# Expert weight streaming in the MoE stage: one DMA per weight matrix for a pair of experts

A Trainium2 kernel in raw Bass, reviewed for correctness before it was run.

## The reference

~~~python
import math
import jax, jax.numpy as jnp
from jax import lax
import numpy as np
D_MODEL = 1024
BATCH = 1
SEQ = 256
DEPTH = 1
DEC_BATCH = 1
DEC_SEQ = 64
PAST_LEN = 256
CHUNK = 64
Q_BLOCK = 128
A_HEADS = 8
A_DH = 64
A_DV = 2 * A_DH
B_HEADS = 16
B_DH = 64
ROPE_THETA = 500000.0
ROPE_DIMS = A_DH // 4
N_GROUPS = 4
EXP_PER_GROUP = 8
N_EXPERTS = N_GROUPS * EXP_PER_GROUP
TOP_K = 2
D_EXPERT = 256
EPS = 1e-6
NEG_INF = -1e30
A_QW = 2 * A_HEADS * A_DH
A_KW = 2 * A_HEADS * A_DH
A_VW = A_HEADS * A_DV
B_W = B_HEADS * B_DH
IN_COLS = A_QW + A_KW + A_VW + 3 * B_W + 2 * D_MODEL
kernel_name = 'hybrid_diffattn_stickbreak_hmoe_stream_step'
def _rmsnorm(x, g):
    xf = x.astype(jnp.float32)
    y = xf * lax.rsqrt(jnp.mean(xf * xf, axis=-1, keepdims=True) + EPS)
    return (y * g.astype(jnp.float32)).astype(x.dtype)
def _partial_rope(x, pos):
    half = ROPE_DIMS // 2
    inv_freq = jnp.exp(-math.log(ROPE_THETA) * 2.0 * jnp.arange(half, dtype=jnp.float32) / ROPE_DIMS)
    ang = pos.astype(jnp.float32)[:, None] * inv_freq[None, :]
    cos = jnp.cos(ang)[None, :, None, :]
    sin = jnp.sin(ang)[None, :, None, :]
    xf = x.astype(jnp.float32)
    x1 = xf[..., :half]
    x2 = xf[..., half:ROPE_DIMS]
    out = jnp.concatenate([x1 * cos - x2 * sin, x2 * cos + x1 * sin, xf[..., ROPE_DIMS:]], axis=-1)
    return out.astype(x.dtype)
def _diff_attention(q, k, v, q_off, lam, lam_init, subln_g):
    bsz, tq = q.shape[0], q.shape[1]
    tk = k.shape[1]
    qb = Q_BLOCK if tq % Q_BLOCK == 0 else tq
    qf = q.astype(jnp.float32) * (1.0 / math.sqrt(A_DH))
    kf = k.astype(jnp.float32)
    vf = v.astype(jnp.float32)
    outs = []
    for j in range(tq // qb):
        t0 = q_off + j * qb
        kend = min(tk, ((t0 + qb - 1) // CHUNK + 1) * CHUNK)
        s = jnp.einsum('bqhd,bkhd->bhqk', qf[:, j * qb:(j + 1) * qb], kf[:, :kend])
        qpos = t0 + jnp.arange(qb)
        kpos = jnp.arange(kend)
        mask = (kpos[None, :] // CHUNK) <= (qpos[:, None] // CHUNK)
        p = jax.nn.softmax(jnp.where(mask, s, NEG_INF), axis=-1)
        p = p.reshape(bsz, A_HEADS, 2, qb, kend)
        a = p[:, :, 0] - lam * p[:, :, 1]
        outs.append(jnp.einsum('bhqk,bkhd->bqhd', a, vf[:, :kend]))
    o = jnp.concatenate(outs, axis=1)
    return _rmsnorm(o, subln_g) * (1.0 - lam_init)
def _stick_breaking(q, k, v, q_off):
    tq = q.shape[1]
    tk = k.shape[1]
    qb = Q_BLOCK if tq % Q_BLOCK == 0 else tq
    qf = q.astype(jnp.float32) * (1.0 / math.sqrt(B_DH))
    kf = k.astype(jnp.float32)
    vf = v.astype(jnp.float32)
    outs = []
    for j in range(tq // qb):
        t0 = q_off + j * qb
        kend = max(1, min(tk, t0 + qb - 1))
        z = jnp.einsum('bqhd,bkhd->bhqk', qf[:, j * qb:(j + 1) * qb], kf[:, :kend])
        qpos = t0 + jnp.arange(qb)
        kpos = jnp.arange(kend)
        mask = kpos[None, :] < qpos[:, None]
        log_beta = jax.nn.log_sigmoid(z)
        log_rest = jnp.where(mask, jax.nn.log_sigmoid(-z), 0.0)
        after = lax.cumsum(log_rest, axis=3, reverse=True) - log_rest
        w = jnp.where(mask, jnp.exp(log_beta + after), 0.0)
        outs.append(jnp.einsum('bhqk,bkhd->bqhd', w, vf[:, :kend]))
    return jnp.concatenate(outs, axis=1)
def _hier_moe(h, w_rg, b_rg, w_re, b_re, w1, w3, w2):
    bsz, t, d = h.shape
    hf = h.reshape(bsz * t, d)
    n = hf.shape[0]
    rows = jnp.arange(n)
    pg = jax.nn.softmax((hf @ w_rg + b_rg).astype(jnp.float32), axis=-1)
    g_sel = jnp.argmax(pg, axis=-1)
    pg_sel = pg[rows, g_sel][:, None]
    le = (hf @ w_re + b_re).astype(jnp.float32).reshape(n, N_GROUPS, EXP_PER_GROUP)
    pe = jax.nn.softmax(le[rows, g_sel], axis=-1)
    top_w, top_i = lax.top_k(pe, TOP_K)
    top_w = top_w / jnp.sum(top_w, axis=-1, keepdims=True) * pg_sel
    eid = g_sel[:, None] * EXP_PER_GROUP + top_i
    gate = jnp.sum(jax.nn.one_hot(eid, N_EXPERTS, dtype=jnp.float32) * top_w[..., None], axis=1)
    hid = jax.nn.silu(jnp.einsum('nd,edf->nef', hf, w1)) * jnp.einsum('nd,edf->nef', hf, w3)
    hid = hid * gate[..., None].astype(hid.dtype)
    y = jnp.einsum('nef,efd->nd', hid, w2)
    return y.reshape(bsz, t, d)
def _layer(x, c, past, lam_init, norm1_g, norm2_g, w_ada, b_ada, w_in, a_qnorm_g, a_knorm_g,
           a_lam_q1, a_lam_k1, a_lam_q2, a_lam_k2, a_subln_g, w_oa, w_ob, w_out,
           w_rg, b_rg, w_re, b_re, w1, w3, w2):
    bsz, t, _ = x.shape
    q_off = 0 if past is None else past[0].shape[1]
    pos = q_off + jnp.arange(t)
    mod = jax.nn.silu(c) @ w_ada + b_ada
    sh1, sc1, g1, sh2, sc2, g2 = [m[:, None, :] for m in jnp.split(mod, 6, axis=-1)]
    h = _rmsnorm(x, norm1_g) * (1.0 + sc1) + sh1
    proj = h @ w_in
    o1 = A_QW
    o2 = o1 + A_KW
    o3 = o2 + A_VW
    o4 = o3 + B_W
    o5 = o4 + B_W
    o6 = o5 + B_W
    o7 = o6 + D_MODEL
    qa = proj[..., :o1].reshape(bsz, t, 2 * A_HEADS, A_DH)
    ka = proj[..., o1:o2].reshape(bsz, t, 2 * A_HEADS, A_DH)
    va = proj[..., o2:o3].reshape(bsz, t, A_HEADS, A_DV)
    qs = proj[..., o3:o4].reshape(bsz, t, B_HEADS, B_DH)
    ks = proj[..., o4:o5].reshape(bsz, t, B_HEADS, B_DH)
    vs = proj[..., o5:o6].reshape(bsz, t, B_HEADS, B_DH)
    gate_a = jax.nn.sigmoid(proj[..., o6:o7])
    gate_b = jax.nn.sigmoid(proj[..., o7:])
    qa = _partial_rope(_rmsnorm(qa, a_qnorm_g), pos)
    ka = _partial_rope(_rmsnorm(ka, a_knorm_g), pos)
    if past is None:
        ka_all, va_all, ks_all, vs_all = ka, va, ks, vs
    else:
        ka_all = jnp.concatenate([past[0].astype(ka.dtype), ka], axis=1)
        va_all = jnp.concatenate([past[1].astype(va.dtype), va], axis=1)
        ks_all = jnp.concatenate([past[2].astype(ks.dtype), ks], axis=1)
        vs_all = jnp.concatenate([past[3].astype(vs.dtype), vs], axis=1)
    lam = (jnp.exp(jnp.sum(a_lam_q1.astype(jnp.float32) * a_lam_k1.astype(jnp.float32)))
           - jnp.exp(jnp.sum(a_lam_q2.astype(jnp.float32) * a_lam_k2.astype(jnp.float32))) + lam_init)
    oa = _diff_attention(qa, ka_all, va_all, q_off, lam, lam_init, a_subln_g).astype(x.dtype)
    ob = _stick_breaking(qs, ks_all, vs_all, q_off).astype(x.dtype)
    mix = gate_a * (oa.reshape(bsz, t, A_VW) @ w_oa) + gate_b * (ob.reshape(bsz, t, B_W) @ w_ob)
    x = x + g1 * (mix @ w_out)
    h2 = _rmsnorm(x, norm2_g) * (1.0 + sc2) + sh2
    x = x + g2 * _hier_moe(h2, w_rg, b_rg, w_re, b_re, w1, w3, w2)
    return x, (ka, va, ks, vs)
def setup_inputs(seed: int = 0) -> dict:
    key = jax.random.key(seed)
    ks = jax.random.split(key, 32)
    f32 = jnp.float32
    def nrm(k, shape, scale):
        return jax.random.normal(k, shape, dtype=f32) * scale
    D = D_MODEL
    return {
        'x_prompt': nrm(ks[0], (BATCH, SEQ, D), 1.0),
        'x_sample': nrm(ks[1], (DEC_BATCH, DEC_SEQ, D), 1.0),
        'cache_a_k': nrm(ks[2], (DEPTH, DEC_BATCH, PAST_LEN, 2 * A_HEADS, A_DH), 1.0),
        'cache_a_v': nrm(ks[3], (DEPTH, DEC_BATCH, PAST_LEN, A_HEADS, A_DV), 1.0),
        'cache_b_k': nrm(ks[4], (DEPTH, DEC_BATCH, PAST_LEN, B_HEADS, B_DH), 1.0),
        'cache_b_v': nrm(ks[5], (DEPTH, DEC_BATCH, PAST_LEN, B_HEADS, B_DH), 1.0),
        'c_prompt': nrm(ks[6], (BATCH, D), 1.0),
        'c_sample': nrm(ks[7], (DEC_BATCH, D), 1.0),
        'norm1_g': 1.0 + nrm(ks[8], (DEPTH, D), 0.02),
        'norm2_g': 1.0 + nrm(ks[9], (DEPTH, D), 0.02),
        'w_ada': nrm(ks[10], (DEPTH, D, 6 * D), 0.5 * D ** -0.5),
        'b_ada': nrm(ks[11], (DEPTH, 6 * D), 0.02),
        'w_in': nrm(ks[12], (DEPTH, D, IN_COLS), D ** -0.5),
        'a_qnorm_g': 1.0 + nrm(ks[13], (DEPTH, A_DH), 0.02),
        'a_knorm_g': 1.0 + nrm(ks[14], (DEPTH, A_DH), 0.02),
        'a_lam_q1': nrm(ks[15], (DEPTH, A_DH), 0.1),
        'a_lam_k1': nrm(ks[16], (DEPTH, A_DH), 0.1),
        'a_lam_q2': nrm(ks[17], (DEPTH, A_DH), 0.1),
        'a_lam_k2': nrm(ks[18], (DEPTH, A_DH), 0.1),
        'a_subln_g': 1.0 + nrm(ks[19], (DEPTH, A_DV), 0.02),
        'w_oa': nrm(ks[20], (DEPTH, A_VW, D), A_VW ** -0.5),
        'w_ob': nrm(ks[21], (DEPTH, B_W, D), B_W ** -0.5),
        'w_out': nrm(ks[22], (DEPTH, D, D), D ** -0.5),
        'w_rg': nrm(ks[23], (DEPTH, D, N_GROUPS), D ** -0.5),
        'b_rg': nrm(ks[24], (DEPTH, N_GROUPS), 0.01),
        'w_re': nrm(ks[25], (DEPTH, D, N_EXPERTS), D ** -0.5),
        'b_re': nrm(ks[26], (DEPTH, N_EXPERTS), 0.01),
        'w1': nrm(ks[27], (DEPTH, N_EXPERTS, D, D_EXPERT), D ** -0.5),
        'w3': nrm(ks[28], (DEPTH, N_EXPERTS, D, D_EXPERT), D ** -0.5),
        'w2': nrm(ks[29], (DEPTH, N_EXPERTS, D_EXPERT, D), D_EXPERT ** -0.5),
    }
def reference(x_prompt, x_sample, cache_a_k, cache_a_v, cache_b_k, cache_b_v, c_prompt, c_sample,
              norm1_g, norm2_g, w_ada, b_ada, w_in, a_qnorm_g, a_knorm_g, a_lam_q1, a_lam_k1,
              a_lam_q2, a_lam_k2, a_subln_g, w_oa, w_ob, w_out, w_rg, b_rg, w_re, b_re, w1, w3, w2):
    xp = x_prompt
    xs = x_sample
    rows_p = ([], [], [], [])
    rows_s = ([], [], [], [])
    for l in range(DEPTH):
        lam_init = 0.8 - 0.6 * math.exp(-0.3 * l)
        params = (norm1_g[l], norm2_g[l], w_ada[l], b_ada[l], w_in[l], a_qnorm_g[l], a_knorm_g[l],
                  a_lam_q1[l], a_lam_k1[l], a_lam_q2[l], a_lam_k2[l], a_subln_g[l], w_oa[l], w_ob[l],
                  w_out[l], w_rg[l], b_rg[l], w_re[l], b_re[l], w1[l], w3[l], w2[l])
        xp, new_p = _layer(xp, c_prompt, None, lam_init, *params)
        past = (cache_a_k[l], cache_a_v[l], cache_b_k[l], cache_b_v[l])
        xs, new_s = _layer(xs, c_sample, past, lam_init, *params)
        for lst, r in zip(rows_p, new_p):
            lst.append(r)
        for lst, r in zip(rows_s, new_s):
            lst.append(r)
    return (xp, xs,
            jnp.stack(rows_p[0]), jnp.stack(rows_p[1]), jnp.stack(rows_p[2]), jnp.stack(rows_p[3]),
            jnp.stack(rows_s[0]), jnp.stack(rows_s[1]), jnp.stack(rows_s[2]), jnp.stack(rows_s[3]))
_drawn_inputs = setup_inputs
def setup_inputs(seed=0):
    import zlib
    import numpy as np
    out = dict(_drawn_inputs(seed))
    spreads = {}
    factors = {'cache_b_k': 7.11,
     'cache_b_v': 3.284,
     'norm1_g': 3.039,
     'norm2_g': 6.121,
     'a_qnorm_g': 8.0,
     'a_knorm_g': 2.926,
     'a_lam_q1': 7.977,
     'a_lam_k1': 8.0,
     'a_lam_q2': 8.0,
     'a_lam_k2': 8.0,
     'a_subln_g': 8.0,
     'b_rg': 8.0,
     'b_re': 8.0,
     'cache_a_k': 8.0,
     'cache_a_v': 8.0}
    for name, (base, spread) in spreads.items():
        noise = np.random.default_rng([zlib.crc32(name.encode()), seed]).standard_normal(out[name].shape)
        drawn = base * np.exp(spread * noise) if base else spread * noise
        out[name] = __import__('jax').numpy.asarray(drawn.astype(out[name].dtype))
    for name, factor in factors.items():
        out[name] = (out[name] * factor).astype(out[name].dtype)
    return out
~~~

## The kernel before

This version passed the check below.

Parts that the change does not touch are left out, as marked.

~~~python
from contextlib import ExitStack
import numpy as np
import concourse.bass as bass
from concourse import mybir
P = 128
D = 1024
KD = D // P
SEQ, DEC, PAST = 256, 64, 256
TOK = SEQ + DEC
TILES = 3
PADDED = TILES * P
A_HEADS, B_PAIRS = 8, 8
GROUPS, PER_GROUP = 4, 8
EXPERTS = GROUPS * PER_GROUP
PAIRS = EXPERTS // 2
RING = 3
FE = 256
SLOTS = 64
MAX_ROUNDS = TOK // SLOTS
EPS = 1e-6
ADA_GROUP = (0, 0, 0, 1, 1, 1, 2, 3)
NEG = -1e30
NO_ROW = 1 << 16
LAM_INIT = 0.2
ADA_COLS = 256
UNIT = 3 * P
MIX_COLS = 256
ALU = mybir.AluOpType
ACT = mybir.ActivationFunctionType
AX = mybir.AxisListType.X
# ... lines 31 to 34 left out
C_ID, C_TRI, C_LT, C_ROPEC, C_ROPES = 0, 128, 256, 384, 432
C_THR, C_W4, C_W8, C_ALL = 480, 485, 489, 497
L_SLOT, L_FOLD, L_ROW, L_ALL = 0, 128, 164, 176
# ... lines 38 to 60 left out
SEQUENCES = ((0, slice(0, SEQ)), (1, slice(SEQ, TOK)))
PADDED_SEQUENCES = ((0, slice(0, SEQ)), (1, slice(SEQ, PADDED)))
def rows_of(t):
    return P if t < 2 else DEC
def build(nc, t_in, t_out):
    g = t_in
    ctx = ExitStack()
    with ctx:
        def sem(name):
            return ctx.enter_context(nc.semaphore(name))
        top = nc.sbuf_base
        end = top + nc.sbuf_bytes_remaining
        def place(name, shape, dt, at):
            assert at + 4 * int(np.prod(shape[1:])) <= end, name
            return nc.alloc_sbuf_tensor_at(name, shape, dt, offset=at)
        cursor = [(top + 31) // 32 * 32]
        def take(name, shape, dt=F32):
            at = cursor[0]
            cursor[0] += (4 * int(np.prod(shape[1:])) + 31) // 32 * 32
            return place(name, shape, dt, at)
        cst = take("cst", [P, C_ALL])
        ident = cst[:, C_ID:C_ID + P]
        tri_neg = cst[:, C_TRI:C_TRI + P]
        before = cst[:, C_LT:C_LT + P]
        ones = take("ones", [P, P])
        ones_neg = take("ones_neg", [P, P])
        eps = take("eps", [P, 1])
        lam_at = cursor[0]
        lam_rows = take("lam_rows", [P, 4, 64])
        lam_prod = take("lam_prod", [P, 2, 64])
        lam_sum = take("lam_sum", [P, 2])
        lam_exp = take("lam_exp", [P, 2])
        neg_lam = take("neg_lam", [P, 1])
        gqk = take("gqk", [P, 4, 64])
        vec_rows = take("vec_rows", [80, P])
        vec_cols = take("vec_cols", [P, 80])
        c_cols = take("c_cols", [P, KD, 32])
        c_sig = take("c_sig", [80, P])
        lam_end = cursor[0]
        subln = take("subln", [P, 1])
        mod = take("mod", [P, 48, 2])
        gain1 = take("gain1", [P, KD, 2])
        stat = take("stat", [P, 3])
        stat_ln = take("stat_ln", [P, 3])
        rstd = take("rstd", [P, 3])
        rw_at = cursor[0]
        rw = take("rw", [P, KD, 64])
        rb = take("rb", [P, 1])
        cursor[0] = max(cursor[0], rw_at + 4 * 2 * TILES * 3 * EXPERTS)
        x_sb = take("x_sb", [P, TILES, D])
        xnT = take("xnT", [P, KD, PADDED])
        hT_hi = take("hT_hi", [P, KD, PADDED], F32R)
        hT_lo = take("hT_lo", [P, KD, PADDED], F32R)
        oT_hi = take("oT_hi", [P, KD, TOK], F32R)
        oT_lo = take("oT_lo", [P, KD, TOK], F32R)
        hT_at = cursor[0] - 4 * (2 * KD * PADDED + 2 * KD * TOK)
        raw_at = cursor[0]
        raw = [take(f"raw{j}", [P, KD, UNIT]) for j in range(2)]
        split_at = cursor[0]
        w_hi = [take(f"w_hi{j}", [P, KD, UNIT], F32R) for j in range(2)]
        w_lo = [take(f"w_lo{j}", [P, KD, UNIT], F32R) for j in range(2)]
        attn_at = cursor[0]
        stage = [take(f"stage{j}", [P, TILES, UNIT]) for j in range(2)]
        a_kc = [take(f"a_kc{j}", [P, 2, P]) for j in range(2)]
        a_vc = [take(f"a_vc{j}", [P, 2, P]) for j in range(2)]
        qkT = take("qkT", [P, 1024])
        sq = take("sq", [P, TILES, 256])
        ss = take("ss", [P, 12])
        ss_ln = take("ss_ln", [P, 12])
        rs = take("rs", [P, 12])
        rope_x = take("rope_x", [P, TILES, 4, 16])
        rope_y = take("rope_y", [P, TILES, 4, 16])
        probs = [take(f"probs{m}", [P, 704]) for m in range(2)]
        amap = take("amap", [P, 768])
        aT = take("aT", [P, 768])
        v_keep = [take(f"v_keep{j}", [P, TILES, P]) for j in range(2)]
        a_mx = take("a_mx", [P, 2, 3])
        a_nmx = take("a_nmx", [P, 2, 3])
        a_sum = take("a_sum", [P, 2, 3])
        a_rec = take("a_rec", [P, 2, 3])
        osq = take("osq", [P, TILES, P])
        o_ss = take("o_ss", [P, 3])
        o_ln = take("o_ln", [P, 3])
        o_rs = take("o_rs", [P, 3])
        o_n = take("o_n", [P, TILES, P])
        a_end = cursor[0]
        ada_at = [hT_at + 8 * D * k for k in range(5)] + [(end - 24 * D) // 32 * 32 + 8 * D * k for k in range(3)]
        ada_first = [place(f"ada_first{k}", [P, 2 * D], F32, ada_at[k]) for k in range(KD)]
        first_rows = place("first_rows", [P, D // 2], F32, ada_at[4] + 8 * D)
        assert ada_at[4] + 8 * D + 2 * D <= raw_at
        late_rows, h_sample = xnT[:, :, 0:P], xnT[:, :, TOK:PADDED]
        ada_late = [take(f"ada_late{n}", [P, KD, ADA_COLS]) for n in range(2)]
        cursor[0] = a_end
        xn = place("xn", [P, TILES, D], F32, attn_at)
        h_full = place("h_full", [P, KD, PADDED], F32, attn_at + 4 * (2 * TILES * UNIT + 8 * P))
        cursor[0] = attn_at
        b_qT = [take(f"b_qT{j}", [P, TOK]) for j in range(2)]
        b_kT = [take(f"b_kT{j}", [P, 640]) for j in range(2)]
        b_vT = take("b_vT", [P, PADDED])
        b_v = [take(f"b_v{j}", [P, TILES, P]) for j in range(2)]
        b_ktok = [take(f"b_ktok{j}", [P, TILES, P]) for j in range(2)]
        b_kc = [take(f"b_kc{j}", [P, 2, P]) for j in range(2)]
        b_vc = [take(f"b_vc{j}", [P, 2, P]) for j in range(2)]
        z_na = [take(f"z_na{f}", [P, 2, n]) for f, n in ((0, 384), (1, 192))]
        z_sp = [take(f"z_sp{f}", [P, 2, n]) for f, n in ((0, 384), (1, 192))]
        z_w = [take(f"z_w{f}", [P, 2, n]) for f, n in ((0, 384), (1, 192))]
        b_end = cursor[0]
        sig = [place(f"sig{m}", [P, TOK], F32, attn_at + 4 * TOK * m) for m in range(2)]
        sig_r = [place(f"sig_r{m}", [P, TOK], F32, attn_at + 4 * TOK * (2 + m)) for m in range(2)]
        late = attn_at + 16 * TOK
        wtmp = place("wtmp", [P, TILES, MIX_COLS], F32, late)
        mT_hi, mT_lo = (place(n, [P, KD, TOK], F32R, b_end - 4 * KD * TOK * (2 - j)) for j, n in enumerate(("mT_hi", "mT_lo")))
        assert b_end - 8 * KD * TOK >= late + 4 * TILES * MIX_COLS
        g1b, gain2b, shift2b = (place(n, [P, 2, D], F32, b_end + 8 * D * j) for j, n in enumerate(("g1b", "gain2b", "shift2b")))
        ew = []
        cursor[0] = ew_at = (end - RING * 2 * 4 * (2 * KD * FE + 2 * D)) // 32 * 32
        for q in range(2 * RING):
            ew.append((take(f"e{q}_w1", [P, KD, FE]), take(f"e{q}_w3", [P, KD, FE]), take(f"e{q}_w2", [P, 2, D])))
        ya, yb = (place(n, [P, TILES, D], F32, ew_at + 2 * 4 * (2 * KD * FE + 2 * D) * (j + 1)) for j, n in enumerate(("ya", "yb")))
        cursor[0] = hT_at
        g2b = take("g2b", [P, 2, D])
        rows_at = cursor[0]
        sqs = place("sqs", [P, TILES, D], F32, rows_at)
        h2tok = place("h2tok", [P, TILES, D], F32, rows_at)
        xg = [take(f"xg{q}", [P, D]) for q in range(RING)]
        y_at = cursor[0]
        y_sb = [take(f"y_sb{j}", [P, D]) for j in range(2)]
        rnd_i = take("rnd_i", [P, 1], I32)
        rk = take("rk", [P, 2 * TILES])
        idx = take("idx", [P, 2, PAIRS], U32)
        row_w = take("row_w", [P, PAIRS])
        assert cursor[0] <= ew_at
        cursor[0] = hT_at - 4 * KD * PADDED
        xgT = [take(f"xgT{j}", [P, KD, P]) for j in range(2)]
        R = place("R", [P, 2 * TILES, P], F32, cursor[0] - 4 * D)
        hid = [take(f"hid{j}", [P, FE]) for j in range(2)]
        hidT = [take(f"hidT{j}", [P, 2, P]) for j in range(2)]
        assert cursor[0] <= hT_at
        cursor[0] = lam_at
        h_e = [take(f"h_e{j}", [P, FE]) for j in range(2)]
        h_s = [take(f"h_s{j}", [P, FE]) for j in range(2)]
        late_cst = take("late_cst", [P, L_ALL])
        assert cursor[0] <= lam_end
        modT = place("modT", [32, 2 * P], F32, lam_at)
        EV = place("EV", [P, 2 * TILES, 3, EXPERTS], F32, rw_at)
        cursor[0] = y_at
        lgT = take("lgT", [P, PADDED])
        lg = take("lg", [P, TILES, 36])
        gmax = take("gmax", [P, TILES])
        lsub = take("lsub", [P, TILES, 4])
        pgsum = take("pgsum", [P, TILES])
        pg = take("pg", [P, TILES])
        g1h = take("g1h", [P, TILES, 4])
        gtie = take("gtie", [P, TILES, 4])
        gtm = take("gtm", [P, TILES])
        lsel4 = take("lsel4", [P, TILES, 4, 8])
        lsel = take("lsel", [P, TILES, 8])
        etie = take("etie", [P, TILES, 8])
        etm = take("etm", [P, TILES])
        m1 = take("m1", [P, TILES])
        m2 = take("m2", [P, TILES])
        eh1 = take("eh1", [P, TILES, 8])
        eh2 = take("eh2", [P, TILES, 8])
        e2 = take("e2", [P, TILES])
        wsum = take("wsum", [P, TILES])
        w_tok = take("w_tok", [P, 2, TILES])
        E1 = take("E1", [P, 2, TILES, EXPERTS])
        M = take("M", [P, TILES, EXPERTS])
        rtmp = take("rtmp", [P, 2, TILES, EXPERTS])
        cnt = take("cnt", [P, 1])
        thr = take("thr", [P, MAX_ROUNDS])
        rnd = take("rnd", [P, 1])
        assert cursor[0] <= y_at + 8 * D
        ps = ctx.enter_context(nc.psum_tensor("ps", [P, 8, 512], F32))
        h2_dram = nc.dram_tensor("h2_rows", [PADDED, D], F32).ap()
        mod_dram = nc.dram_tensor("mod_rows", [2, 4 * D], F32).ap()
        y_dram = nc.dram_tensor("expert_rows", [1 + 2 * TOK, D], F32).ap()
        small_in = sem("small_in"); rows_in = sem("rows_in"); x_in = sem("x_in"); router_in = sem("router_in")
        setup_done = sem("setup_done")
        c_act = sem("c_act"); c_dve = sem("c_dve"); col_T = sem("col_T"); vec_ready = sem("vec_ready")
        raw_loaded = [sem(f"raw_loaded{j}") for j in range(2)]
        unit0_in = sem("unit0_in"); ada_in = [sem(f"ada_in{n}") for n in range(4)]; late_in = [sem(f"late_in{n}") for n in range(2)]
        ada_used = sem("ada_used"); late_used = sem("late_used")
        late_out = sem("late_out"); mod_ready = sem("mod_ready")
        lam_dve = sem("lam_dve"); lam_act = sem("lam_act")
        n_rstd = sem("n_rstd"); n_scaled = sem("n_scaled"); n_T = sem("n_T")
        n_out_a = sem("n_out_a"); n_out_v = sem("n_out_v")
        h_mod = sem("h_mod"); h_hi = sem("h_hi"); h_ready = sem("h_ready")
        split_half = sem("split_half"); split_hi = sem("split_hi"); split_done = sem("split_done");
        a_cache = [sem(f"a_cache{j}") for j in range(2)]
        a_proj = sem("a_proj"); a_staged = sem("a_staged")
        a_sq = sem("a_sq"); a_ss = sem("a_ss"); a_rs = sem("a_rs"); a_scaled = sem("a_scaled"); a_roped = sem("a_roped")
        a_stored = [sem(f"a_stored{j}") for j in range(2)]
        a_qkT = sem("a_qkT"); a_qkT_act = sem("a_qkT_act"); a_qkT_dve = sem("a_qkT_dve")
        a_s = [sem(f"a_s{f}") for f in range(2)]
        a_max = [sem(f"a_max{f}") for f in range(2)]
        a_exp = [sem(f"a_exp{f}") for f in range(2)]
        a_comb = sem("a_comb")
        a_aT = sem("a_aT"); a_aT_act = sem("a_aT_act"); a_aT_dve = sem("a_aT_dve")
        a_vkept = sem("a_vkept"); a_pv = sem("a_pv"); a_osq = sem("a_osq"); a_oss = sem("a_oss"); a_ors = sem("a_ors"); a_on = sem("a_on")
        a_oT = sem("a_oT"); a_ohi = sem("a_ohi"); a_olo = sem("a_olo")
        b_cache = [sem(f"b_cache{j}") for j in range(2)]
        b_q = sem("b_q"); b_k = sem("b_k"); b_vp = sem("b_vp")
        b_q_out = sem("b_q_out"); b_k_out = sem("b_k_out"); b_v_out = sem("b_v_out"); b_vT_out = sem("b_vT_out"); b_tv = sem("b_tv")
        b_tk = sem("b_tk"); b_tk_out = sem("b_tk_out"); b_tc = sem("b_tc"); b_tc_out = sem("b_tc_out")
        b_stored = [sem(f"b_stored{j}") for j in range(2)]
        b_z = sem("b_z"); b_zero = sem("b_zero"); b_l = sem("b_l"); b_sp = sem("b_sp"); b_spm = sem("b_spm")
        b_c = sem("b_c"); b_w = sem("b_w"); b_wm = sem("b_wm"); b_o = sem("b_o"); b_ohi = sem("b_ohi"); b_olo = sem("b_olo")
        x_g = sem("x_g"); x_o = sem("x_o"); x_e = sem("x_e"); x_mix = sem("x_mix")
        m_hi = sem("m_hi"); m_ready = sem("m_ready")
        modT_done = sem("modT_done"); modT_out = sem("modT_out"); mod_stored = sem("mod_stored"); late_loads = sem("late_loads")
        g2_in = sem("g2_in")
        o_done = sem("o_done"); o_added = sem("o_added")
        h2_ready = sem("h2_ready"); h2_T = sem("h2_T"); h2_Ta = sem("h2_Ta"); h2_Tv = sem("h2_Tv"); h2_stored = sem("h2_stored")
        r_half = sem("r_half"); r_lgT = sem("r_lgT")
        r_log = sem("r_log"); r_arg = sem("r_arg"); r_exp = sem("r_exp")
        r_M = sem("r_M"); r_rows = sem("r_rows"); r_slot = sem("r_slot"); rounds_ready = sem("rounds_ready")
        tab_out = sem("tab_out"); tab_ready = sem("tab_ready")
        w1_in = [sem(f"w1_in{q}") for q in range(RING)]; w3_in = [sem(f"w3_in{q}") for q in range(RING)]; w2_in = [sem(f"w2_in{q}") for q in range(RING)]
        gathered = [sem(f"gathered{q}") for q in range(RING)]
        e_Ta = sem("e_Ta"); e_Tb = sem("e_Tb"); e_xTa = sem("e_xTa"); e_xTv = sem("e_xTv")
        e_h = sem("e_h"); e_exp = sem("e_exp"); e_hid = sem("e_hid")
        e_hT = sem("e_hT"); e_hTc = sem("e_hTc")
        e_y = sem("e_y"); e_ya = sem("e_ya"); e_yv = sem("e_yv")
        y_stored = [sem(f"y_stored{j}") for j in range(2)]
        back = [sem(f"back{t}") for t in range(TILES)]
        y_done = sem("y_done"); y_sample_done = sem("y_sample_done"); stored = sem("stored")
        ADA_BANK = 1
        S_A, S_MIXA, S_B, S_MIXB, S_OUT = 0, 8, 16, 24, 32
        UNITS = S_OUT + 4
# ... lines 291 to 295 left out
        def ring_count(r, p):
            return r * len(range(p % RING, PAIRS, RING)) + p // RING + 1
        block = ctx.enter_context(nc.Block())
        @block.sync
        def _(sp):
# ... lines 301 to 321 left out
                sp.dma_start(raw[j][:, :, 0:MIX_COLS], src[:, :, bass.ds(c * MIX_COLS, MIX_COLS)]).then_inc(raw_loaded[j], 48)
            def cache(kc, vc, ks, vs, h, s):
                sp.dma_start(kc[:], ks.rearrange("(t p) n -> p t n", p=P)[:, :, bass.ds(h * P, P)]).then_inc(s, 16)
                sp.dma_start(vc[:], vs.rearrange("(t p) n -> p t n", p=P)[:, :, bass.ds(h * P, P)]).then_inc(s, 16)
            def store(src_k, src_v, outs, h, s):
                kp, vp, kss, vss = outs
                for dst, src in ((kp, src_k), (vp, src_v)):
                    sp.dma_start(dst.rearrange("(t p) n -> p t n", p=P)[:, :, bass.ds(h * P, P)], src[:, 0:2, :]).then_inc(s, 16)
                for dst, src in ((kss, src_k), (vss, src_v)):
                    sp.dma_start(dst[:, bass.ds(h * P, P)], src[0:DEC, 2, :]).then_inc(s, 16)
            def a_cache_load(h, j, first):
                if not first:
                    sp.wait_ge(a_qkT, h - 1)
                    sp.wait_ge(a_pv, h - 1)
                cache(a_kc[j], a_vc[j], g["cache_a_k"], g["cache_a_v"], h, a_cache[j])
            def a_weights(h, j):
                sp.wait_ge(split_done, S_A + h + 1)
                sp.wait_ge(a_proj, 3 * h + 1)
                load_unit(0, h + 2, j)
            def a_store(h, j):
                sp.wait_ge(a_roped, h + 1)
                store(stage[j][:, :, P:2 * P], stage[j][:, :, 2 * P:3 * P],
                      [t_out[n] for n in ("a_k_prompt", "a_v_prompt", "a_k_sample", "a_v_sample")], h, a_stored[j])
            sp.wait_ge(n_T, KD)
            sp.wait_ge(ada_used, KD)
            a_cache_load(0, 0, True)
            a_cache_load(1, 1, True)
            a_weights(0, 0)
            a_weights(1, 1)
            a_store(0, 0)
            for n in range(2):
                load_late(0, n)
            with sp.Fori(1, 3) as i:
                for j in range(2):
                    a_weights(2 * i + j, j)
                    a_store(2 * i + j - 1, 1 - j)
                    a_cache_load(2 * i + j, j, False)
                    for n in range(2):
                        load_late(2 * i + j - 1, n)
            for j in range(2):
                sp.wait_ge(split_done, S_A + 7 + j)
                sp.wait_ge(a_proj, 3 * (6 + j) + 1)
                load_prj(j, prj3[0] if j else w_in3[:, :, 6 * D:7 * D], 0)
                a_store(5 + j, 1 - j)
                a_cache_load(6 + j, j, False)
                for n in range(2):
                    load_late(5 + j, n)
            a_store(7, 1)
            for n in range(2):
                load_late(7, n)
            def mix_loads(gate_col, prj, s0, c):
                for j in range(2):
                    units = sp.to_reg(s0 + 2 * c - 1 + j)
                    sp.wait_ge(small_in, 16)
                    sp.wait_ge(split_done, units)
                    load_prj(j, prj if j else w_in3[:, :, gate_col:gate_col + D], c)
            with sp.Fori(1, 4) as c:
                mix_loads(6 * D, prj3[0], S_MIXA, c)
            for j in range(2):
                sp.wait_ge(split_done, S_B - 1 + j)
                load_unit(3 * D, j, j)
            def b_iteration(p, j, load, first):
                if load:
                    sp.wait_ge(split_done, S_B + p + 1)
                    load_unit(3 * D, p + 2, j)
                if first:
                    sp.wait_ge(a_olo, A_HEADS)
                    sp.wait_ge(x_mix, 8)
                    sp.wait_ge(a_stored[j], 4 * 64)
                    sp.wait_ge(a_stored[1 - j], 4 * 64)
                else:
                    sp.wait_ge(b_tc, p - 1)
                    sp.wait_ge(b_o, p - 1)
                cache(b_kc[j], b_vc[j], g["cache_b_k"], g["cache_b_v"], p, b_cache[j])
            def b_store(p, j):
                sp.wait_ge(b_tk_out, p + 1)
                sp.wait_ge(b_v_out, p + 1)
                store(b_ktok[j][:], b_v[j][:],
                      [t_out[n] for n in ("b_k_prompt", "b_v_prompt", "b_k_sample", "b_v_sample")], p, b_stored[j])
            b_iteration(0, 0, True, True)
            b_iteration(1, 1, True, True)
            sp.wait_ge(modT_out, 1)
            sp.dma_start(late_cst[:], g["shape_constants"][:, C_ALL:C_ALL + L_ALL]).then_inc(late_loads, 16)
            sp.dma_start(mod_dram.rearrange("s (c p) -> c s p", p=P), modT[:].rearrange("c (s p) -> c s p", s=2)).then_inc(mod_stored, 16)
            sp.wait_ge(mod_stored, 16)
            for dst, at in ((g1b, 0), (shift2b, D), (gain2b, 2 * D)):
                sp.dma_start(dst[:], mod_dram[:, at:at + D].partition_broadcast(P)).then_inc(late_loads, 16)
            b_store(0, 0)
            with sp.Fori(1, 3) as i:
                for j in range(2):
                    b_iteration(2 * i + j, j, True, False)
                    b_store(2 * i + j - 1, 1 - j)
            for j in range(2):
                b_iteration(6 + j, j, False, False)
                sp.wait_ge(split_done, S_B + 7 + j)
                load_prj(j, prj3[1] if j else w_in3[:, :, 7 * D:8 * D], 0)
                b_store(5 + j, 1 - j)
            b_store(7, 1)
            with sp.Fori(1, 4) as c:
                mix_loads(7 * D, prj3[1], S_MIXB, c)
            for u in range(4):
                sp.wait_ge(split_done, S_OUT - 1 + u)
                load_prj(u % 2, prj3[2], u)
            def load_pair(r, p):
                if p == RING - 1:
                    sp.wait_ge(h2_ready, 3)
                q, after = p % RING, sp.to_reg(PAIRS * r + max(p, 2))
                sp.wait_ge(small_in, 16)
                sp.wait_ge(e_h, after)
                for w, name, landed in ((0, "w1", w1_in), (1, "w3", w3_in)):
                    for half in range(2):
                        sp.dma_start(ew[2 * q + half][w][:],
                                     g[name].rearrange("e (p k) f -> e p k f", k=KD)[2 * p + half]).then_inc(landed[q], 16)
                sp.wait_ge(small_in, 16)
                sp.wait_ge(e_y, after)
                for half in range(2):
                    sp.dma_start(ew[2 * q + half][2][:],
                                 g["w2"].rearrange("e (p m) d -> e p m d", m=2)[2 * p + half]).then_inc(w2_in[q], 16)
                sp.free_register(after)
            def load_first_pair(r):
                def piece(half, w):
                    name, landed = (("w1", w1_in), ("w3", w3_in), ("w2", w2_in))[w]
                    src = (g[name].rearrange("e (p m) d -> e p m d", m=2) if w == 2 else
                           g[name].rearrange("e (p k) f -> e p k f", k=KD))[half]
                    sp.dma_start(ew[half][w][:], src).then_inc(landed[0], 16)
                after = sp.to_reg(PAIRS * r + 2)
                sp.wait_ge(x_o, 8)
                sp.wait_ge(e_h, after)
                sp.wait_ge(e_y, after)
                piece(0, 0)
                sp.wait_ge(split_done, S_OUT + 3)
                piece(0, 1)
                piece(0, 2)
                sp.wait_ge(split_done, S_OUT + 4)
                piece(1, 0)
                sp.wait_ge(o_done, 9)
                piece(1, 1)
                piece(1, 2)
                sp.free_register(after)
            sp.wait_ge(x_g, 8)
            sp.dma_start(g2b[:], mod_dram[:, 3 * D:4 * D].partition_broadcast(P)).then_inc(g2_in, 16)
            count = sp.alloc_register("sp_rounds")
            sp.reg_mov(count, 1)
            with sp.Fori(0, count) as r:
                load_first_pair(r)
                sp.wait_ge(o_done, 12)
                sp.wait_ge(o_added, 12)
                for p in range(1, PAIRS):
                    load_pair(r, p)
                sp.wait_ge(rounds_ready, 1)
                sp.reg_load(count, rnd_i[0:1, 0:1])
            for t in range(2):
                sp.wait_ge(y_done, t + 1)
                sp.dma_start(t_out["y_prompt"][t * P:(t + 1) * P], x_sb[:, t, :]).then_inc(stored, 16)
            sp.wait_ge(y_sample_done, 1)
            sp.dma_start(t_out["y_sample"], x_sb[0:DEC, 2, :]).then_inc(stored, 16)
            sp.wait_ge(stored, 48)
            for s in a_stored + b_stored:
                sp.wait_ge(s, 4 * 64)
        @block.tensor
        def _(pe):
            def bank(b):
                return ps[:, b, :]
            def mm3(out, lhs_hi, lhs_lo, rhs_hi, rhs_lo, first, last):
                nc.tensor.matmul(out, lhs_hi, rhs_hi, start=first, stop=False, skip_group_check=True)
                nc.tensor.matmul(out, lhs_hi, rhs_lo, start=False, stop=False, skip_group_check=True)
                return nc.tensor.matmul(out, lhs_lo, rhs_hi, start=False, stop=last, skip_group_check=True)
            def mm(out, lhs, rhs, first, last=True):
                return nc.tensor.matmul(out, lhs, rhs, start=first, stop=last, skip_group_check=True)
            for s in (e_h, e_h, e_y, e_y, e_hT, e_hT):
                pe.nop().then_inc(s, 1)
            pe.wait_ge(c_dve, 1)
            nc.tensor.transpose(ps[:, 0, 0:80], vec_rows[:], ident[0:80, 0:80]).then_inc(col_T, 1)
            pe.wait_ge(vec_ready, 1)
            def ada(buf, out, done):
                n = ADA_COLS // len(out)
                for k in range(KD):
                    for m in range(len(out)):
                        last = mm(out[m], c_cols[:, k, :], buf[:, k, m * n:(m + 1) * n], k == 0, k == KD - 1)
                last.then_inc(done, 1)
            def rows_to_columns(src, k, b):
                for t in range(TILES):
                    last = nc.tensor.transpose(ps[:, b, t * P:(t + 1) * P], src[:, t, k * P:(k + 1) * P], ident)
                return last
            def first_columns(ks):
                for k in ks:
                    pe.wait_ge(ada_in[ADA_GROUP[k]], 16 * ADA_GROUP.count(ADA_GROUP[k]))
                    for j in range(4):
                        last = mm(ps[32 * j:32 * j + 32, 7, :], c_cols[:, k, :], ada_first[k][:, j * 512:(j + 1) * 512],
                                  k == 0, k == KD - 1)
                    last.then_inc(ada_used, 1)
            first_columns(range(3))
            pe.wait_ge(n_scaled, 3)
            for k in range(KD - 1):
                rows_to_columns(xn, k, k).then_inc(n_T, 1)
            pe.wait_ge(n_out_a, 1)
            rows_to_columns(xn, KD - 1, 0).then_inc(n_T, 1)
            first_columns(range(3, KD))
            pe.wait_ge(n_out_a, 5)
            pe.wait_ge(n_out_v, 3)
            for m in range(4):
                last = nc.tensor.transpose(ps[:, 5, m * P:(m + 1) * P], first_rows[:, m * P:(m + 1) * P], ident)
            last.then_inc(col_T, 1)
            def ada_chunk(h, n):
                pe.wait_ge(late_in[n], 16 * (h - 2))
                ada(ada_late[n], [ps[32 * b:32 * b + 32, ADA_BANK, 384:512] for b in (2 * n, 2 * n + 1)], late_used)
            def mix_products(j, m, ks):
                rhs_hi, rhs_lo = ((hT_hi, hT_lo), (oT_hi, oT_lo))[j]
                sl = slice(m * P, (m + 1) * P)
                for k in ks:
                    last = mm3(ps[:, 2 * j + m, 0:TOK], w_hi[j][:, k, sl], w_lo[j][:, k, sl],
                               rhs_hi[:, k, 0:TOK], rhs_lo[:, k, 0:TOK], k == 0, k == KD - 1)
                return last
            def mix_part(c, s0, j, first, begun=0):
                done, used = ((x_g, x_e), (x_o, x_mix))[j]
                pe.wait_ge(split_done, s0 + 2 * c + j + 1)
                if not first:
                    pe.wait_ge(used, (0 if s0 == S_MIXA else 8) + 2 * c)
                mix_products(j, 0, range(begun, KD))
                mix_products(j, 1, range(KD)).then_inc(done, 1)
            def gate(c, s0, first):
                mix_part(c, s0, 0, first)
            def mix(c, s0, first, begun=0):
                if not first:
                    gate(c, s0, False)
                mix_part(c, s0, 1, first, begun)
            def proj_sample(h, j, first):
                if first:
# ... lines 550 to 856 left out
            def gather_T(r, p):
                rows, n1 = pe.to_reg(16 * ring_count(r, p)), pe.to_reg(PAIRS * r + p + 1)
                pe.wait_ge(rounds_ready, 1)
                pe.wait_ge(gathered[p % RING], rows)
                pe.wait_ge(e_xTa, n1)
                for k in range(4):
                    last = nc.tensor.transpose(ps[:, 0, k * P:(k + 1) * P], xg[p % RING][:, k:D:KD], ident)
                last.then_inc(e_Ta, 1)
                pe.wait_ge(e_xTv, n1)
                for k in range(4, KD):
                    last = nc.tensor.transpose(ps[:, 1, (k - 4) * P:(k - 3) * P], xg[p % RING][:, k:D:KD], ident)
                last.then_inc(e_Tb, 1)
                pe.free_register(rows)
                pe.free_register(n1)
            def hidden(r, p):
                j, q = p % 2, p % RING
                loaded, n1, n2 = (pe.to_reg(v) for v in (32 * ring_count(r, p), PAIRS * r + p + 1, PAIRS * r + p + 2))
                pe.wait_ge(rounds_ready, 1)
# ... lines 875 to 878 left out
                for w in range(2):
                    if w:
                        pe.wait_ge(w3_in[q], loaded)
                    for k in range(KD):
                        for half in range(2):
                            c = slice(SLOTS * half, SLOTS * (half + 1))
                            last = mm(ps[c, 2 + j, w * FE:(w + 1) * FE], xgT[j][:, k, c], ew[2 * q + half][w][:, k, :],
                                      w == 0 and k == 0, k == KD - 1)
                last.then_inc(e_h, 1)
                for v in (loaded, n1, n2):
                    pe.free_register(v)
            def hid_T(r, p):
# ... lines 891 to 895 left out
                for m in range(2):
                    last = nc.tensor.transpose(ps[:, 4, m * P:(m + 1) * P], hid[j][:, m:FE:2], ident)
                last.then_inc(e_hT, 1)
                pe.free_register(n1)
                pe.free_register(n3)
            def down(r, p):
                j, q = p % 2, p % RING
                loaded, n1, n2 = (pe.to_reg(v) for v in (32 * ring_count(r, p), PAIRS * r + p + 1, PAIRS * r + p + 2))
                pe.wait_ge(rounds_ready, 1)
                pe.wait_ge(w2_in[q], loaded)
                pe.wait_ge(e_hTc, n2)
                pe.wait_ge(e_ya, n1)
                pe.wait_ge(e_yv, n1)
                for part in range(2):
                    for m in range(2):
                        for half in range(2):
                            c = slice(SLOTS * half, SLOTS * (half + 1))
                            last = mm(ps[c, 5 + part, :], hidT[j][:, m, c], ew[2 * q + half][2][:, m, part * 512:(part + 1) * 512],
                                      m == 0, m == 1)
                last.then_inc(e_y, 1)
# ... lines 916 to 929 left out
        def _(act):
            A = nc.scalar.activation
# ... lines 932 to 1176 left out
            def expo(r, p):
                act.wait_ge(e_h, PAIRS * r + p + 3)
                act.wait_ge(e_hid, PAIRS * r + p + 1)
                A(h_e[p % 2][:], ps[:, 2 + p % 2, 0:FE], ACT.Exp, scale=-1.0).then_inc(e_exp, 1)
            def hid_out(r, p):
                act.wait_ge(e_hT, PAIRS * r + p + 3)
# ... lines 1183 to 1200 left out
        def _(dve):
            V = nc.vector
# ... lines 1203 to 1536 left out
            def swiglu(r, p):
# ... lines 1538 to 1542 left out
                dve.drain()
                V.tensor_tensor(h_s[j][:], h_s[j][:], ps[:, 2 + j, 0:FE], ALU.mult)
                dve.drain()
                dve.wait_ge(e_hT, PAIRS * r + p + 1)
                V.tensor_tensor(hid[j][:], h_s[j][:], ps[:, 2 + j, FE:2 * FE], ALU.mult).then_inc(e_hid, 1)
            def rows_out(r, p):
                dve.wait_ge(e_y, PAIRS * r + p + 3)
# ... lines 1550 to 1582 left out
        def _(pool):
            G = nc.gpsimd
# ... lines 1585 to 1672 left out
            def gather(r, p):
                if p >= RING:
                    n = pool.to_reg(PAIRS * r + p - RING + 1)
                    pool.wait_ge(setup_done, 1)
                    pool.wait_ge(e_Tb, n)
                    pool.free_register(n)
                G.indirect_dma_start(xg[p % RING][:], None, h2_dram,
                                     bass.IndirectOffsetOnAxis(ap=idx[:, 0, p:p + 1], axis=0),
                                     bounds_check=PADDED - 1, oob_is_err=False).then_inc(gathered[p % RING], 16)
            def scatter(r, p):
                j = p % 2
# ... lines 1684 to 1692 left out
            with pool.Fori(0, rounds) as r:
# ... lines 1694 to 1696 left out
                pool.free_register(after)
                for p in range(RING):
                    gather(r, p)
                for p in range(PAIRS):
                    if p + RING < PAIRS:
                        gather(r, p + RING)
                    scatter(r, p)
            stored_rows = pool.to_reg(128 * rounds + 16)
# ... lines 1705 to 1718 left out
_SHAPES = (("y_prompt", (1, SEQ, D)), ("y_sample", (1, DEC, D)),
# ... lines 1720 to 1723 left out
def kernel(**inputs):
# ... lines 1725 to 1735 left out
    t_in = {name: nc.dram_tensor("in_" + name, a.shape, mybir.dt.from_np(a.dtype), kind="ExternalInput").ap()
            for name, a in arrays.items()}
    t_out = {name: nc.dram_tensor("out_" + name, (shape[-3] * shape[-2] * shape[-1] // D, D) if len(shape) == 5 else shape[1:],
# ... lines 1739 to 1743 left out
~~~

## The change

Each pair of experts needs w1, w3 and w2 for both of its experts, and the version before loaded them with six DMAs per pair. This version lays a view `ep[q]` over a whole ring slot, with the two experts as an inner dimension. It fetches w1, w3 and w2 for both experts with one DMA each, so the sync queue issues three larger transfers per pair. Every transfer raises its semaphore by 32, so the waits on the tensor engine stay as they are.

~~~diff
--- before.py
+++ after.py
@@ -175,8 +175,9 @@
         ew = []
         cursor[0] = ew_at = (end - RING * 2 * 4 * (2 * KD * FE + 2 * D)) // 32 * 32
         for q in range(2 * RING):
             ew.append((take(f"e{q}_w1", [P, KD, FE]), take(f"e{q}_w3", [P, KD, FE]), take(f"e{q}_w2", [P, 2, D])))
+        ep = [place(f"ep{q}", [P, 2, 2 * KD * FE + 2 * D], F32, ew_at + 2 * 4 * (2 * KD * FE + 2 * D) * q) for q in range(RING)]
         ya, yb = (place(n, [P, TILES, D], F32, ew_at + 2 * 4 * (2 * KD * FE + 2 * D) * (j + 1)) for j, n in enumerate(("ya", "yb")))
         cursor[0] = hT_at
         g2b = take("g2b", [P, 2, D])
         rows_at = cursor[0]
@@ -428,16 +429,14 @@
                 q, after = p % RING, sp.to_reg(PAIRS * r + max(p, 2))
                 sp.wait_ge(small_in, 16)
                 sp.wait_ge(e_h, after)
                 for w, name, landed in ((0, "w1", w1_in), (1, "w3", w3_in)):
-                    for half in range(2):
-                        sp.dma_start(ew[2 * q + half][w][:],
-                                     g[name].rearrange("e (p k) f -> e p k f", k=KD)[2 * p + half]).then_inc(landed[q], 16)
+                    sp.dma_start(ep[q][:, :, w * KD * FE:(w + 1) * KD * FE],
+                                 g[name].rearrange("e (p k) f -> p e (k f)", k=KD)[:, 2 * p:2 * p + 2, :]).then_inc(landed[q], 32)
                 sp.wait_ge(small_in, 16)
                 sp.wait_ge(e_y, after)
-                for half in range(2):
-                    sp.dma_start(ew[2 * q + half][2][:],
-                                 g["w2"].rearrange("e (p m) d -> e p m d", m=2)[2 * p + half]).then_inc(w2_in[q], 16)
+                sp.dma_start(ep[q][:, :, 2 * KD * FE:2 * KD * FE + 2 * D],
+                             g["w2"].rearrange("e (p m) d -> p e (m d)", m=2)[:, 2 * p:2 * p + 2, :]).then_inc(w2_in[q], 32)
                 sp.free_register(after)
             def load_first_pair(r):
                 def piece(half, w):
                     name, landed = (("w1", w1_in), ("w3", w3_in), ("w2", w2_in))[w]
~~~

## The check

The check is the build for the chip, then a run in the instruction-level simulator with its race detector on. The run must end, and the outputs must be finite and agree with the reference within bounds. The ways it can end:

A. it passes
B. a data race: two accesses to the same memory (SBUF, PSUM or DRAM) that nothing orders, a PSUM bank conflict among them
C. a semaphore race: a wait that different increments can meet, or an increment or clear that is not ordered with a wait and can change what the wait sees
D. deadlock or hang: instructions wait on each other for ever, whether the build finds the cycle, the simulator stops, or the run times out
E. NaN or inf turns up in an output or on the way
F. wrong values: finite, but they differ from the reference by more than the check allows
G. a read of memory that was never written or still holds another tile's data, or an access out of bounds
H. the build refuses the kernel: no space, an operand or instruction that the hardware rules do not allow, or a check of the builder such as low-precision accumulation
I. the chip stops the program with an error

## The review, before the run

**Address of the new view.** This is the riskiest point, because writes now go through `ep` while the matmuls still read `ew`.
- `e_w1` and `e_w3` take 8·256·4 = 8192 bytes per partition each, and `e_w2` takes 2·1024·4 = 8192. All are multiples of 32, so `take` adds no padding.
- One expert is 24576 bytes, so `ew[2q+half]` starts at `ew_at + 24576·(2q+half)`.
- `ep[q]` starts at `ew_at + 2*4*(2*KD*FE+2*D)*q` = `ew_at + 49152·q`, with an inner row of 6144 floats = 24576 bytes.
- `ep[q][:, half, 0:2048]`, `2048:4096` and `4096:6144` are therefore exactly w1, w3 and w2 of `ew[2q+half]`.
- `ep[2]` ends at `ew_at + 147456`, which is at most `end`, so the assertion in `place` holds.

**Source layout.**
- `"e (p k) f -> p e (k f)"` gives partition p the rows 8p..8p+7. The inner dimensions k (step 256) and f (step 1) fuse into one run of 2048.
- The slice `[:, 2*p:2*p+2, :]` is [128, 2, 2048], the destination's shape.
- w2 with m=2 gives runs of 2·1024 = 2048 in the same way.
- The element order equals the old `e p k f` and `e p m d`, so `ew[...][w][:, k, :]` reads the same values and the numerics do not change.

**DMA legality.**
- Three dimensions, with the partition in dim 0 and the expert step inside the partition's row.
- The slowest dimension is 128 on both sides. There are 256 runs of 8 KiB, far below any descriptor limit.
- An increment above 16 on a single transfer is not new: `load_prj` already uses `.then_inc(raw_loaded[j], 48)` on one DMA from the same engine. The Trainium skill's DMA page says the sequencer adds the excess for a larger multiple of 16.

**Counts.**
- `hidden` and `down` wait for `32 * ring_count(r, p)`. Before, each pair gave 16+16; now it gives 32 at once.
- Pair 0 still uses `load_first_pair`, whose two pieces per matrix give 16+16 on `landed[0]`.
- Slot 0 in round 0 counts 32 (p=0), 64 (p=3), and so on up to 192 (p=15). `ring_count` adds 6 per round for q=0 and 5 for q=1 and q=2. These agree.
- The excess may arrive early, but a target needs the whole 32. The next DMA on that semaphore is issued only after the consumer has passed its wait, so it cannot fill in the count.

**Reuse of a slot.**
- `e_h` and `e_y` start at 2 through the `pe.nop()` increments. Loading p=3 waits for `e_h >= 3`, meaning pair 0's w1 and w3 products are done; w2 then waits for `e_y >= 3`.
- In round 1, p=1 waits for 18, so all 16 pairs of round 0 are finished.
- Each merged DMA stands behind the same wait that guarded both of its halves.
- Earlier owners of the region keep their guards: `o_done`, `o_added`, and `h2_ready` for p=2. `ya` and `yb` lie in slots 1 and 2, and their guards are untouched.

**Least trusted place.** The w1 write is strided: bytes 0–8191 and 24576–32767 of the slot. It may run while `down` of the previous owner still reads w2 at 16384–24575.
- Real bytes do not overlap. Only a detector working on bounding ranges would object.
- The version before already lets stores of neighbouring heads write interleaved column blocks of one DRAM tensor, through `store` with `bass.ds(h * P, P)`. It passed, which argues for exact patterns.
- `ew[2]` to `ew[5]` are now never written under their own names. This matters only if initialisation were tracked by tensor rather than by address. The plan is full of tensors placed over others by offset, so address tracking is the natural reading.

**Also safe.** No wait was added or removed, so no new cycle can arise. The names `ep0`–`ep2` do not collide with other visible names. No PSUM access changed.

Chances: A 91, B 3, C 1, D 1, E 0.5, F 1, G 1, H 1, I 0.5.

Forecast: A

## The result

The version read memory that it had not written, or went out of bounds.

~~~text
RuntimeError: Attempt to read data for sbuf tensor e2_w1_159 (id: 116) accessed memory that's potentially conflicting with
  - ep1_172 (line 75, 
~~~

## The repair

A later version passed the same check. Against the failing version:

~~~diff
--- before.py
+++ after.py
@@ -168,21 +168,24 @@
         sig = [place(f"sig{m}", [P, TOK], F32, attn_at + 4 * TOK * m) for m in range(2)]
         sig_r = [place(f"sig_r{m}", [P, TOK], F32, attn_at + 4 * TOK * (2 + m)) for m in range(2)]
         late = attn_at + 16 * TOK
         wtmp = place("wtmp", [P, TILES, MIX_COLS], F32, late)
         mT_hi, mT_lo = (place(n, [P, KD, TOK], F32R, b_end - 4 * KD * TOK * (2 - j)) for j, n in enumerate(("mT_hi", "mT_lo")))
         assert b_end - 8 * KD * TOK >= late + 4 * TILES * MIX_COLS
         g1b, gain2b, shift2b = (place(n, [P, 2, D], F32, b_end + 8 * D * j) for j, n in enumerate(("g1b", "gain2b", "shift2b")))
         ew = []
         cursor[0] = ew_at = (end - RING * 2 * 4 * (2 * KD * FE + 2 * D)) // 32 * 32
+        ep = [take(f"ep{q}", [P, 2, 2 * KD * FE + 2 * D]) for q in range(RING)]
         for q in range(2 * RING):
-            ew.append((take(f"e{q}_w1", [P, KD, FE]), take(f"e{q}_w3", [P, KD, FE]), take(f"e{q}_w2", [P, 2, D])))
-        ep = [place(f"ep{q}", [P, 2, 2 * KD * FE + 2 * D], F32, ew_at + 2 * 4 * (2 * KD * FE + 2 * D) * q) for q in range(RING)]
+            one = ep[q // 2][:, q % 2, :]
+            ew.append((one[:, 0:KD * FE].rearrange("p (k f) -> p k f", k=KD),
+                       one[:, KD * FE:2 * KD * FE].rearrange("p (k f) -> p k f", k=KD),
+                       one[:, 2 * KD * FE:2 * KD * FE + 2 * D].rearrange("p (m d) -> p m d", m=2)))
         ya, yb = (place(n, [P, TILES, D], F32, ew_at + 2 * 4 * (2 * KD * FE + 2 * D) * (j + 1)) for j, n in enumerate(("ya", "yb")))
         cursor[0] = hT_at
         g2b = take("g2b", [P, 2, D])
         rows_at = cursor[0]
         sqs = place("sqs", [P, TILES, D], F32, rows_at)
         h2tok = place("h2tok", [P, TILES, D], F32, rows_at)
         xg = [take(f"xg{q}", [P, D]) for q in range(RING)]
         y_at = cursor[0]
         y_sb = [take(f"y_sb{j}", [P, D]) for j in range(2)]
~~~

## Why

**Two names for the same bytes.** The old lines allocate eighteen tensors with `take(f"e{q}_w1", ...)`, `e{q}_w3` and `e{q}_w2`. The change adds `ep = [place(f"ep{q}", ...)]`, three more allocations over the same bytes. `place` ends in `nc.alloc_sbuf_tensor_at`, which is line 75 of the file, so `ep1` is a tensor of its own and not a view of `e2_w1`. The numbers in the message agree. `e2_w1` is the seventh of the eighteen and carries 159, so the eighteenth is 170, `ep0` is 171 and `ep1` is 172.

**Order of events.**
- `load_first_pair` still writes pair 0 through `ew[half][w][:]`, and pair 0's products read `ew[0]` and `ew[1]`. Writer and reader use the same names.
- `load_pair(r, 1)` has q = 1 and writes w1 with `sp.dma_start(ep[q][:, :, w * KD * FE:(w + 1) * KD * FE], ...)`. The message fits a simulator that from then on counts those bytes as data of `ep1`.
- `hidden(r, 1)`, whose wait for w1 is not among the printed lines, issues its first product with w = 0, k = 0, half = 0. It reads `ew[2 * q + half][w][:, k, :]`, which is `ew[2][0]`, that is `e2_w1`.
- The read is declared for `e2_w1`, but the bytes were last written as `ep1`. The tool stops with "Attempt to read data for sbuf tensor e2_w1_159 (id: 116) accessed memory that's potentially conflicting with" followed by `ep1_172`.

Among the printed lines, pair 1 of the first round is the first to read `e2_w1`. Slot 1 is next loaded for pair 4, and that load waits for `e_h` to reach 4. With the two starting nops, that means pairs 0 and 1 have finished their products.

Overlap alone is not refused. The version before placed `xn` over `stage`, and `ya` over slot 1, and passed. The refusal comes from writing under one name and reading under the other.

**The repair.** `ep` becomes the only allocation, through `take`. Each entry of `ew` becomes a slice of it: `one = ep[q // 2][:, q % 2, :]`, cut in three and rearranged to the old shapes. The `place` line is deleted. All lines of the repair serve this one purpose. The DMAs through `ep`, pair 0's pieces through `ew` and the products through `ew` now all name the same three tensors.

The addresses do not move. One `ep` takes 2·6144·4 = 49152 bytes, what the six old tensors took. The loads, increments and waits are also the same. So the repair gives the tool a true account of a data flow whose bytes were already right. It does not hide a defect in the data, and it leaves the ownership check in force.

**Not settled.** The message is cut off after `ep1`, so other conflicting tensors may have been listed. It does not show whether the tool moves ownership byte by byte at each write or in some coarser way. Slot 0 would have the same mismatch at pair 3, written through `ep0` and read through `ew[0]` and `ew[1]`, but the run ended earlier (not run).

## On a chip

Most likely only the checker objects. The skill's page "SBUF — State Buffer" describes an operand as a start address with steps and counts, so a tensor's name does not reach the engine, and by the code's arithmetic the `ep` writes land on exactly the bytes the `ew` reads use, behind the same semaphores. The repaired version passed the simulator with the same addresses and waits; neither version's run on a chip is shown.

## The review in hindsight

The review found the exact place and then dismissed it: "`ew[2]` to `ew[5]` are now never written under their own names. This matters only if initialisation were tracked by tensor rather than by address. The plan is full of tensors placed over others by offset, so address tracking is the natural reading." G got 1.

The inference does not hold. The printed overlays, such as `xn` over `stage`, share space, and none of them is shown written under one name and read under the other. As far as the printed lines go, their passing says nothing about such a pair. Where the printed lines of the version before name a part of a tensor without a new allocation, they slice that tensor, as in `late_rows, h_sample = xnT[:, :, 0:P], xnT[:, :, TOK:PADDED]` and `ident = cst[:, C_ID:C_ID + P]`. That contrast, with `place` calling `nc.alloc_sbuf_tensor_at` for `ep`, gave reason before any run to suspect that the change did something new.

The dismissal was also too narrow. `ew[0]` and `ew[1]` would be read after an `ep0` write from pair 3 on, so the question went beyond first initialisation.

The checks of addresses, source layout, counts and slot reuse hold. The repaired version passed with those same DMAs and waits.

## What to carry to other kernels

When a change adds a second allocation at the offset of an existing one, ask whether any byte is written under one name and read under the other. This simulator refused such a read although address, layout and semaphores were right. Overlays that pass because each phase writes and reads under its own name are no evidence that aliases of live data pass. Make one allocation and derive every view of it by slicing and rearranging.
